# Transformer encoder block: two gated FFNs, mixing layer and cross-attention

A Trainium2 kernel in raw Bass, and a series of changes to it. Each change is traced through the code, then its result is given.

Five engine programs run side by side and are ordered only by counted semaphores. The sync engine streams weight units through the four-slot buffer `raw`; the activation engine makes `w_hi`, the vector engine makes `w_lo`, and the tensor engine multiplies both parts into `acc`, with `w_hi_done`, `w_lo_done` and `w_used` pacing the ring. Between units the tensor engine transposes 512-column chunks (the "fills") from `h`, `stage`, `memq`, `uv` or `vb` into PSUM, and the other two engines split most of them into hi and lo operands, counted by `t_full`, `t_hi` and `t_read`. The vector engine adds each output chunk to the residual and raises `res_done`; sums of squares (`sq_done`) lead to `rstd`, which the GpSimd engine writes and announces on `stat_out`. Small products for the spatial gate, the mixing heads and cross-attention share the PSUM tensor `aux`, counted by `aux_full` and `aux_read`.

## The inputs

The reference program's inputs, by name, type and shape:

~~~text
x: float32 [1, 256, 2048]
mem: float32 [1, 256, 2048]
ffn1_norm: float32 [1, 2048]
ffn1_w_in: float32 [1, 2048, 11264]
ffn1_w_out: float32 [1, 5632, 2048]
mix_norm: float32 [1, 2048]
w_mix_in: float32 [1, 2048, 5120]
ln_v_gain: float32 [1, 1024]
ln_v_bias: float32 [1, 1024]
spatial_w: float32 [1, 8, 128, 128]
spatial_b: float32 [1, 8, 128]
gnorm_a: float32 [1, 1024]
gnorm_b: float32 [1, 1024]
w_mix_out: float32 [1, 2048, 2048]
cross_norm: float32 [1, 2048]
mem_norm: float32 [1, 2048]
w_cq: float32 [1, 2048, 2048]
w_ckv: float32 [1, 2048, 4096]
w_co: float32 [1, 2048, 2048]
ffn2_norm: float32 [1, 2048]
ffn2_w_in: float32 [1, 2048, 11264]
ffn2_w_out: float32 [1, 5632, 2048]
final_norm: float32 [2048]
~~~

## The kernel

This version passes the check below. Parts that the changes do not touch are left out, as marked.

~~~python
from contextlib import ExitStack
import concourse.bass as bass
from concourse import mybir
from concourse.alu_op_type import AluOpType as ALU
P = 128
D = 2048
TOK = 256
FF = 5632
W_GROUP = 1024
HEADS_B = 8
EPS = 1e-6
CH = 512
NT = TOK // P
UK = 2
RING = 4
DC = D // CH
KT = D // P
U8 = KT // UK
FKT = FF // P
U22 = FKT // UK
FJ = FF // CH
FFN1_IN = 0
FFN1_OUT = FFN1_IN + 2 * FJ * U8
MIX_IN = FFN1_OUT + DC * U22
CKV = MIX_IN + 10 * U8
MIX_OUT = CKV + 2 * DC * U8
CQ = MIX_OUT + DC * U8
CO = CQ + DC * U8
FFN2_IN = CO + DC * U8
FFN2_OUT = FFN2_IN + 2 * FJ * U8
UNITS = FFN2_OUT + DC * U22
MIX_COLS = [1024, 1536, 0, 512, 2048, 3072, 2560, 3584, 4096, 4608]
CKV_COLS = [D + CH * c for c in range(DC)] + [CH * c for c in range(DC)]
FILLS = [("x", DC), ("hid1", FJ), ("h1", DC), ("ws", 1), ("mem", DC), ("qk", 4), ("ya0", 1), ("ya1", 1),
         ("ck0", 1), ("yb0", 1), ("ck1", 1), ("yb1", 1), ("ck2", 1), ("ck3", 1),
         ("h2", DC), ("cq", DC), ("h3", DC), ("hid2", FJ)]
PLAIN_FILLS = ("ws", "qk", "ck0", "ck1", "ck2", "ck3", "cq")
AUX = ["gains", "sgu0", "sgu1"]
# ... lines 39 to 41 left out
STATS = ["x", "h1", "ln0", "ln1", "mem", "ya", "yb", "h2", "h3", "out"]
SQUARES = [("x", DC), ("h1", DC), ("mem", DC), ("ya", 2), ("yb", 2), ("h2", DC), ("h3", DC), ("out", DC)]
GAIN_ROWS = [("ffn1_norm", 16), ("mix_norm", 16), ("gnorm_a", 8), ("gnorm_b", 8), ("cross_norm", 16),
             ("mem_norm", 16), ("ffn2_norm", 16), ("spatial_b", 8)]
GAIN_AT = {}
for _name, _rows in GAIN_ROWS:
    GAIN_AT[_name] = sum(r for _, r in GAIN_ROWS[:len(GAIN_AT)])
N_GAINS = sum(r for _, r in GAIN_ROWS)
STAGED = [("qk", 4), ("ck", DC), ("cq", DC)]
RESIDUAL = [("x", 1), ("h1", DC), ("h2", DC), ("h3", DC), ("out", DC)]
VALUES = [("bv", 2), ("cv", DC)]
def number(order, name, k=0):
    n = 0
    for other, count in order:
        if other == name:
            return n + k
        n += count
    raise KeyError(name)
def split_number(name, k=0):
    return number([f for f in FILLS if f[0] not in PLAIN_FILLS], name, k)
Y_FILLS = ["ya0", "ya1", "yb0", "yb1"]
Y_GAINS = [GAIN_AT["gnorm_a"], GAIN_AT["gnorm_a"] + 4, GAIN_AT["gnorm_b"], GAIN_AT["gnorm_b"] + 4]
CO_PAIR = ([(0, u) for u in range(U8 - 2)] + [(1, u) for u in range(U8 - 2)]
           + [(0, U8 - 2), (0, U8 - 1), (1, U8 - 2), (1, U8 - 1)])
def ring_distance(u, after_long):
    if u >= RING or not after_long:
        return RING
    return U22 % RING if u < U22 % RING else U22 % RING + RING
# ... lines 70 to 76 left out
def encoder_block(nc, x, mem, ffn1_norm, ffn1_w_in, ffn1_w_out, mix_norm, w_mix_in, ln_v_gain,
# ... lines 78 to 81 left out
    ACT = mybir.ActivationFunctionType
    AX = mybir.AxisListType.X
# ... lines 84 to 87 left out
    with ctx:
        def sb(name, shape, dt=f32, scope=ctx):
            return scope.enter_context(nc.sbuf_tensor(name, shape, dt))
        def sem(name):
            return ctx.enter_context(nc.semaphore(name))
        h = sb("h", [P, NT, D])
        a_hi = sb("a_hi", [P, KT, TOK], f32r)
        a_lo = sb("a_lo", [P, KT, TOK], f32r)
        b_hi = sb("b_hi", [P, KT, TOK], f32r)
        b_lo = sb("b_lo", [P, KT, TOK], f32r)
        raw = sb("raw", [P, RING, UK, CH])
        w_hi = sb("w_hi", [P, RING, UK, CH], f32r)
        w_lo = sb("w_lo", [P, RING, UK, CH], f32r)
        stage = sb("stage", [P, NT, CH])
        memq = sb("memq", [P, NT, CH])
        junk = sb("junk", [P, NT, CH])
        row_gain = sb("row_gain", [P, 2, W_GROUP])
        ident = sb("ident", [P, P])
        tri = sb("tri", [P, P])
        ones = sb("ones", [P, P])
        gains_raw = sb("gains_raw", [P, P])
        gains = sb("gains", [P, N_GAINS])
        minus_half = sb("minus_half", [P, 8])
        sq = sb("sq", [P, len(STATS), NT, DC])
        tot = sb("tot", [P, len(STATS), 8])
# ... lines 113 to 136 left out
        acc = ctx.enter_context(nc.psum_tensor("acc", [P, 2 * NT, CH], f32))
        tp = ctx.enter_context(nc.psum_tensor("tp", [P, 4, TOK], f32))
        aux = ctx.enter_context(nc.psum_tensor("aux", [P, 2, CH], f32))
# ... lines 140 to 142 left out
        w_lo_done = sem("w_lo_done")
        w_used = sem("w_used")
        t_full = sem("t_full")
        t_hi = sem("t_hi")
        t_read = sem("t_read")
        aux_full = sem("aux_full")
        aux_read = sem("aux_read")
        o_hi = sem("o_hi")
        x_in = [sem(f"x_in{q}") for q in range(DC)]
        gains_in = sem("gains_in")
        ln_in = sem("ln_in")
        ws_in = sem("ws_in")
        mem_in = sem("mem_in")
        fin_in = sem("fin_in")
        consts = sem("consts")
        silu_done = sem("silu_done")
        hid_done = sem("hid_done")
        staged = sem("staged")
        gelu_done = sem("gelu_done")
# ... lines 162 to 174 left out
        sp_masked = sem("sp_masked")
        ex_done = sem("ex_done")
        exp_done = sem("exp_done")
        ex_masked = sem("ex_masked")
        yb_done = sem("yb_done")
        cq_done = sem("cq_done")
        nmax_done = sem("nmax_done")
        prob_exp = sem("prob_exp")
        prob_done = sem("prob_done")
        out_act = sem("out_act")
        out_dve = sem("out_dve")
        out_stored = sem("out_stored")
        act_self = sem("act_self")
        dve_self = sem("dve_self")
        pool_self = sem("pool_self")
        block = ctx.enter_context(nc.Block())
        def stat(name):
            return STATS.index(name)
        def rate(u, length):
            return len(range(u % RING, length, RING))
        @block.sync
        def _(eng):
            def load(w, row, col, first, u, after_long=False, wait=True):
                if wait:
                    eng.wait_ge(w_lo_done, first + (u - ring_distance(u, after_long) + 1))
                src = w[row * UK * P:(row + 1) * UK * P, bass.ds(col, CH)]
                eng.dma_start(raw[:, u % RING], src.rearrange("(k p) n -> p k n", p=P)
                              ).then_inc(w_loaded[u % RING], 16)
            def chunk(w, col, first, after_long=False):
                for u in range(U8):
                    load(w, u, col, first, u, after_long)
            def ffn_in(w, base):
                for u in range(U8):
                    if base == FFN1_IN and u < DC:
                        eng.dma_start(h[:, :, u * CH:(u + 1) * CH],
                                      x[0, :, u * CH:(u + 1) * CH].rearrange("(t p) n -> p t n", p=P)
                                      ).then_inc(x_in[u], 16)
                    load(w, u, 0, base, u, wait=base != FFN1_IN or u >= RING)
                chunk(w, FF, base + U8)
                with eng.Fori(1, FJ) as j:
                    chunk(w, CH * j, base + 2 * U8 * j)
                    chunk(w, CH * j + FF, base + 2 * U8 * j + U8)
            def ffn_out(w, base):
                for u in range(U22):
                    load(w, u, 0, base, u)
                with eng.Fori(1, DC) as n:
                    for u in range(U22):
                        load(w, u, CH * n, base + U22 * n, u, after_long=True)
# ... lines 223 to 245 left out
        def _(eng):
            steps = [0]
            def chain(ins):
                steps[0] += 1
                ins.then_inc(pool_self, 1)
                eng.wait_ge(pool_self, steps[0])
# ... lines 252 to 258 left out
            def rstd_of(name, n):
                k = stat(name)
                eng.wait_ge(stat_in, k + 1)
                eng.tensor_tensor(rstd[:, k, 0:n], tot[:, k, 0:n], minus_half[:, 0:n], ALU.pow
                                  ).then_inc(stat_out, 1)
            def affine(half):
                cols = slice(half * CH, (half + 1) * CH)
                v = uv[:, :, W_GROUP + half * CH:W_GROUP + (half + 1) * CH]
                eng.wait_ge(v_norm, half + 1)
                if half == 0:
                    eng.wait_ge(ln_in, 32)
                for t in range(NT):
                    last = eng.tensor_tensor(v[:, t], v[:, t], row_gain[:, 0, cols], ALU.mult)
                chain(last)
                for t in range(NT):
                    last = eng.tensor_tensor(v[:, t], v[:, t], row_gain[:, 1, cols], ALU.add)
                last.then_inc(v_affine, 1)
            def load_mem(q):
                if q:
                    eng.wait_ge(t_full, number(FILLS, "mem", q - 1) + 1)
                    eng.wait_ge(sq_done, number(SQUARES, "mem", q - 1) + 1)
                eng.dma_start(memq[:], mem[0, :, q * CH:(q + 1) * CH].rearrange("(t p) n -> p t n", p=P)
                              ).then_inc(mem_in, 16)
            rstd_of("x", NT)
            eng.dma_start(row_gain[:, 0], ln_v_gain[0:1, :].broadcast_to([P, W_GROUP])
                          ).then_inc(ln_in, 16)
            eng.dma_start(row_gain[:, 1], ln_v_bias[0:1, :].broadcast_to([P, W_GROUP])
                          ).then_inc(ln_in, 16)
            load_mem(0)
            eng.wait_ge(t_read, number(FILLS, "h1", 2) + 1)
            eng.dma_start(stage[:].rearrange("p t (g s) -> p (t g) s", s=P),
                          spatial_w[0].rearrange("g t s -> t g s")).then_inc(ws_in, 16)
            rstd_of("h1", NT)
            rstd_of("ln0", 8)
            affine(0)
            load_mem(1)
            rstd_of("ln1", 8)
            affine(1)
            load_mem(2)
            load_mem(3)
            eng.wait_ge(v_affine, 2)
            eng.dma_start(row_gain[:].rearrange("p a n -> p (a n)"),
                          final_norm.rearrange("(a n) -> a n", a=1).broadcast_to([P, D])
                          ).then_inc(fin_in, 16)
            rstd_of("mem", NT)
            rstd_of("ya", NT)
            for j in range(4):
                for src, ready, done in ((sp, sp_done, sp_masked), (ex, exp_done, ex_masked)):
# ... lines 307 to 318 left out
        def _(eng):
            steps = [0]
            def chain(ins):
                steps[0] += 1
                ins.then_inc(act_self, 1)
                eng.wait_ge(act_self, steps[0])
            def split(base, n, u, length=U8, after_long=False, wait=True):
                loads = slot_loads(base, u % RING) + u // RING + rate(u, length) * n
                eng.wait_ge(w_loaded[u % RING], 16 * loads + 16)
                if wait:
                    eng.wait_ge(w_used, base + length * n + (u - ring_distance(u, after_long) + 1))
                eng.activation(w_hi[:, u % RING], raw[:, u % RING], ACT.Copy).then_inc(w_hi_done, 1)
            def fill_hi(fill, dst, gain=None, src=tp):
                eng.wait_ge(t_full, fill + 1)
                if gain is None:
                    eng.activation(dst, src[:], ACT.Copy).then_inc(t_hi, 1)
                    return
                for i in range(4):
                    last = eng.activation(dst[:, i], src[:, i], ACT.Copy,
                                          scale=gains[:, bass.ds(gain + i, 1)])
                last.then_inc(t_hi, 1)
            def squares(name, n, src):
                if name != "x" or n > 0:
                    eng.wait_ge(sq_done, number(SQUARES, name) + n)
                for t in range(NT):
                    last = eng.activation(junk[:, t], src[:, t], ACT.Square,
                                          accum_out=sq[:, stat(name), t, bass.ds(n, 1)])
                last.then_inc(sq_done, 1)
            def residual_squares(name, n):
                eng.wait_ge(res_done, number(RESIDUAL, name) + n + 1)
                squares(name, n, h[:, :, bass.ds(CH * n, CH)])
            def to_stage(first, acc_at, rs, free):
                eng.wait_ge(w_used, first + U8)
                eng.wait_ge(t_full, free + 1)
                for t in range(NT):
                    last = eng.activation(stage[:, t], acc[:, NT * acc_at + t], ACT.Copy,
                                          scale=rstd[:, stat(rs), t:t + 1])
                last.then_inc(staged, 1)
            def ffn_in(base, rs, gate_first, hid, first_hi):
                def gate(j, hid_dst):
                    for u in range(U8):
                        split(base, 2 * j, u)
                        if u == 6:
                            fill_hi(number(FILLS, hid) - 1 + j, hid_dst)
                def up(j):
                    for u in range(U8):
                        split(base, 2 * j + 1, u)
                        if u == 3:
                            eng.wait_ge(stat_out, stat(rs) + 1)
                            eng.wait_ge(w_used, base + U8 + 2 * U8 * j)
                            for t in range(NT):
                                last = eng.activation(stage[:, t], acc[:, t], ACT.Silu,
                                                      scale=rstd[:, stat(rs), t:t + 1])
                            last.then_inc(silu_done, 1)
                gate_first()
                up(0)
                with eng.Fori(1, DC + 1) as j:
                    gate(j, first_hi[:, bass.ds(4 * j - 4, 4), :])
                    up(j)
                with eng.Fori(DC + 1, FJ) as j:
                    gate(j, hid_hi[:, bass.ds(4 * j - 4 - KT, 4), :])
                    up(j)
            def ffn_out(base, hid, name, h_hi, gain):
                for u in range(U22):
                    split(base, 0, u, U22)
                    if u == 6:
                        fill_hi(number(FILLS, hid, FJ - 1), hid_hi[:, FKT - KT - 4:FKT - KT])
                with eng.Fori(1, DC) as n:
                    for u in range(U22):
                        split(base, n, u, U22, after_long=True)
                        if u == 4:
                            eng.wait_ge(res_done, number(RESIDUAL, name) + n)
                            squares(name, n - 1, stage[:])
                        if u == 6 and h_hi is not None:
                            fill_hi(number(FILLS, name) - 1 + n,
                                    h_hi[:, bass.ds(4 * n - 4, 4), :], gain - 4 + 4 * n)
            for name, rows in GAIN_ROWS:
                g = gain_dram[name]
                src = g[0] if name == "spatial_b" else g[0].rearrange("(r p) -> r p", p=P)
                eng.dma_start(gains_raw[GAIN_AT[name]:GAIN_AT[name] + rows, :], src
                              ).then_inc(gains_in, 16)
            def first_gate_of_x():
                eng.wait_ge(aux_read, AUX.index("gains") + 1)
                at = {0: [0], 2: [1], 4: [2], 5: [3]}
                for u in range(U8):
                    for q in at.get(u, []):
                        fill_hi(number(FILLS, "x", q), a_hi[:, 4 * q:4 * q + 4],
                                GAIN_AT["ffn1_norm"] + 4 * q, src=(tp, aux4)[q % 2])
                    split(FFN1_IN, 0, u, wait=u >= RING)
                    if u >= RING:
                        squares("x", u - RING, h[:, :, (u - RING) * CH:(u - RING + 1) * CH])
# ... lines 410 to 480 left out
            def exponentials(head):
                eng.wait_ge(nmax_done, head + 1)
                for t in range(NT):
                    last = eng.activation(prob[:, t], aux4[:, t], ACT.Exp, bias=nmax[:, t:t + 1],
                                          accum_out=esum[:, t:t + 1])
                last.then_inc(prob_exp, 1)
            def head_out_hi(head):
                eng.wait_ge(aux_full, AUX.index(f"o{head}") + 1)
                eng.activation(a_hi[:, 4 * head:4 * head + 4], aux4, ACT.Copy).then_inc(o_hi, 1)
# ... lines 490 to 547 left out
        def _(eng):
            steps = [0]
            def chain(ins):
                steps[0] += 1
                ins.then_inc(dve_self, 1)
                eng.wait_ge(dve_self, steps[0])
            def split(u, count):
                eng.wait_ge(w_hi_done, count + 1)
                eng.tensor_tensor(w_lo[:, u % RING], raw[:, u % RING], w_hi[:, u % RING].bitcast(f32),
                                  ALU.subtract).then_inc(w_lo_done, 1)
            def fill_lo(split_fill, dst, hi, gain=None, src=tp):
                eng.wait_ge(t_hi, split_fill + 1)
                if gain is None:
                    eng.tensor_tensor(dst, src[:], hi.bitcast(f32), ALU.subtract).then_inc(t_read, 1)
                    return
                for i in range(4):
                    last = eng.scalar_tensor_tensor(
                        out=dst[:, i], in0=src[:, i], scalar=gains[:, bass.ds(gain + i, 1)],
                        in1=hi[:, i].bitcast(f32), op0=ALU.mult, op1=ALU.subtract)
                last.then_inc(t_read, 1)
            def fill_copy(fill, dst, scale=1.0):
                eng.wait_ge(t_full, fill + 1)
                eng.tensor_scalar(dst, tp[:], scale, None, ALU.mult).then_inc(t_read, 1)
            def residual(done, acc_at, n, scale=1.0):
                eng.wait_ge(w_used, done)
                cols = h[:, :, bass.ds(CH * n, CH)]
                eng.scalar_tensor_tensor(out=cols, in0=acc[:, bass.ds(NT * acc_at, NT), :], scalar=scale,
                                         in1=cols, op0=ALU.mult, op1=ALU.add).then_inc(res_done, 1)
# ... lines 576 to 588 left out
            def ffn_in(base, rs, gate_first, hid, first_hi, first_lo):
                def hidden(j):
                    eng.wait_ge(silu_done, silus[base] + 1 + j)
                    eng.wait_ge(w_used, base + 2 * U8 + 2 * U8 * j)
                    for t in range(NT):
                        last = eng.scalar_tensor_tensor(
                            out=stage[:, t], in0=acc[:, NT + t], scalar=rstd[:, stat(rs), t:t + 1],
                            in1=stage[:, t], op0=ALU.mult, op1=ALU.mult)
                    last.then_inc(hid_done, 1)
                def gate(j, hi, lo):
                    for u in range(U8):
                        split(u, base + 2 * U8 * j + u)
                        if u == 3:
                            hidden(j - 1)
                        if u == 6:
                            fill_lo(split_number(hid) - 1 + j, lo, hi)
                def up(j):
                    for u in range(U8):
                        split(u, base + 2 * U8 * j + U8 + u)
                        if u == 0 and isinstance(j, int) and rs == "x":
                            mean_square("x", DC, D)
                gate_first()
                up(0)
                with eng.Fori(1, DC + 1) as j:
                    gate(j, first_hi[:, bass.ds(4 * j - 4, 4), :], first_lo[:, bass.ds(4 * j - 4, 4), :])
                    up(j)
                with eng.Fori(DC + 1, FJ) as j:
                    gate(j, hid_hi[:, bass.ds(4 * j - 4 - KT, 4), :],
                         hid_lo[:, bass.ds(4 * j - 4 - KT, 4), :])
                    up(j)
                return hidden
            silus = {FFN1_IN: 0, FFN2_IN: FJ}
            def ffn_out(base, hidden, hid, name, hi, lo, gain):
                for u in range(U22):
                    split(u, base + u)
                    if u == 3:
                        hidden(FJ - 1)
                    if u == 6:
                        fill_lo(split_number(hid, FJ - 1), hid_lo[:, FKT - KT - 4:FKT - KT],
                                hid_hi[:, FKT - KT - 4:FKT - KT])
                if name == "out":
                    eng.wait_ge(fin_in, 16)
                with eng.Fori(1, DC) as n:
                    for u in range(U22):
                        split(u, base + U22 * n + u)
                        if u == 3:
                            eng.wait_ge(w_used, base + U22 * n)
                            eng.scalar_tensor_tensor(
                                out=stage[:], in0=acc[:, bass.ds(NT * ((n - 1) % 2), NT), :], scalar=0.5,
                                in1=h[:, :, bass.ds(CH * n - CH, CH)], op0=ALU.mult, op1=ALU.add
                                ).then_inc(res_done, 1)
                        if u == 5:
                            eng.wait_ge(res_done, number(RESIDUAL, name) + n)
                            cols = h[:, :, bass.ds(CH * n - CH, CH)]
                            if hi is not None:
                                eng.tensor_scalar(cols, stage[:], 1.0, None, ALU.mult)
                            for t in range(NT if hi is None else 0):
                                eng.tensor_tensor(cols[:, t:t + 1], stage[:, t:t + 1],
                                                  final_gain[:, :, bass.ds(CH * n - CH, CH)], ALU.mult)
                        if u == 6 and hi is not None:
                            fill_lo(split_number(name) - 1 + n, lo[:, bass.ds(4 * n - 4, 4), :],
                                    hi[:, bass.ds(4 * n - 4, 4), :], gain - 4 + 4 * n)
            eng.wait_ge(aux_full, AUX.index("gains") + 1)
            eng.tensor_copy(gains[:], aux[:, 0, 0:N_GAINS]).then_inc(aux_read, 1)
            eng.sem_inc(res_done, 1)
            def first_gate_of_x():
                at = {0: [0], 2: [1], 4: [2], 5: [3]}
                for u in range(U8):
                    for q in at.get(u, []):
                        fill_lo(split_number("x", q), a_lo[:, 4 * q:4 * q + 4],
                                a_hi[:, 4 * q:4 * q + 4], GAIN_AT["ffn1_norm"] + 4 * q,
                                src=(tp, aux4)[q % 2])
                    split(u, u)
            hidden = ffn_in(FFN1_IN, "x", first_gate_of_x, "hid1", b_hi, b_lo)
# ... lines 663 to 676 left out
            def apply_v(half):
                v = uv[:, :, W_GROUP + half * CH:W_GROUP + (half + 1) * CH]
                k = stat(f"ln{half}")
                eng.wait_ge(stat_out, k + 1)
                for t in range(NT):
                    for g in range(4):
# ... lines 683 to 687 left out
            def gate_half(half):
                eng.wait_ge(aux_full, AUX.index(f"sgu{half}") + 1)
                eng.wait_ge(gelu_done, 3 + half)
                for g in range(4):
# ... lines 692 to 801 left out
            def row_maxima(head):
                eng.wait_ge(aux_full, AUX.index(f"s{head}") + 1)
                chain(eng.tensor_reduce(out=nmax[:], in_=aux4[:, 0:NT], axis=AX, op=ALU.max))
                eng.tensor_scalar(nmax[:], nmax[:], -1.0, None, ALU.mult).then_inc(nmax_done, 1)
            def normalise(head):
                eng.wait_ge(prob_exp, head + 1)
                chain(eng.reciprocal(esum[:], esum[:]))
                for t in range(NT):
                    last = eng.tensor_scalar(prob[:, t], prob[:, t], esum[:, t:t + 1], None, ALU.mult)
                chain(last)
                eng.sem_inc(prob_done, 1)
                eng.sem_inc(aux_read, 1)
            def copy_prob_t(head):
                eng.wait_ge(aux_full, AUX.index(f"pt{head}") + 1)
                eng.tensor_copy(prob_t[:], aux4[:, 2:4]).then_inc(aux_read, 1)
            def head_out_lo(head):
                eng.wait_ge(o_hi, head + 1)
                g = 4 * head
                eng.tensor_tensor(a_lo[:, g:g + 4], aux4, a_hi[:, g:g + 4].bitcast(f32), ALU.subtract
                                  ).then_inc(aux_read, 1)
            def copy_q_t(head):
                eng.wait_ge(t_full, number(FILLS, "cq", head) + 1)
                chain(eng.tensor_scalar(cq_t[:], tp[:], float(CH) ** -0.5, None, ALU.mult))
                eng.sem_inc(cq_done, 1)
                eng.sem_inc(t_read, 1)
            for c in range(DC):
                first = CQ + U8 * c
                for u in range(U8):
                    split(u, first + u)
                    if u == 0 and c >= 2:
                        row_maxima(c - 2)
                    if u == 2 and c >= 2:
                        normalise(c - 2)
                    if u == 3 and c >= 2:
                        copy_prob_t(c - 2)
                    if u == 4 and c >= 2:
                        head_out_lo(c - 2)
                    if u == 3 and c == 0:
                        residual(first, 1, DC - 1)
                    if u == 6 and c == 0:
                        mean_square("h2", DC, D)
                        fill_lo(split_number("h2", 3), b_lo[:, 12:16], b_hi[:, 12:16],
                                GAIN_AT["cross_norm"] + 12)
                    if u == 6 and c >= 1:
                        copy_q_t(c - 1)
            for u in range(2 * U8):
                split(u, CO + u)
                if u % U8 == 0:
                    row_maxima(2 + u // U8)
                if u % U8 == 2:
                    normalise(2 + u // U8)
                if u % U8 == 3:
                    copy_prob_t(2 + u // U8)
                if u % U8 == 4:
                    head_out_lo(2 + u // U8)
                if u == 6:
                    copy_q_t(3)
            for c in range(2, DC):
                for u in range(U8):
# ... lines 861 to 882 left out
            residual(UNITS, 1, DC - 1, 0.5)
            eng.wait_ge(res_done, number(RESIDUAL, "out", DC - 1) + 1)
            for t in range(NT):
                last = eng.tensor_tensor(stage[:, t], h[:, t, D - CH:D], final_gain[:, 0, D - CH:D],
                                         ALU.mult)
            mean_square("out", DC, D)
            eng.wait_ge(stat_out, stat("out") + 1)
            for n in range(DC):
                src = stage[:, 1] if n == DC - 1 else h[:, 1, n * CH:(n + 1) * CH]
                eng.tensor_scalar(h[:, 1, n * CH:(n + 1) * CH], src, rstd[:, stat("out"), 1:2], None,
                                  ALU.mult).then_inc(out_dve, 1)
        @block.tensor
        def _(eng):
# ... lines 896 to 908 left out
            def unit_d(first, u, hi, lo, acc_at):
                products(first + u, u % RING,
                         lambda i: (hi[:, UK * u + i], lo[:, UK * u + i]), acc_at, u == 0, u == U8 - 1)
            def fill(srcs, dst=tp):
                for k in range(4):
                    for t in range(NT):
                        last = eng.transpose(dst[:, k, t * P:(t + 1) * P], srcs(k, t), ident[:])
                last.then_inc(t_full, 1)
            def from_stage(k, t):
                return stage[:, t, k * P:(k + 1) * P]
            def ffn_in(base, hi, lo, gate_first, hid):
                def up(j):
                    if not isinstance(j, int):
                        eng.wait_ge(hid_done, silus[base] + j)
                    for u in range(U8):
                        unit_d(base + 2 * U8 * j + U8, u, hi, lo, 1)
                gate_first()
                up(0)
                with eng.Fori(1, FJ) as j:
                    eng.wait_ge(silu_done, silus[base] + j)
                    for u in range(U8):
                        unit_d(base + 2 * U8 * j, u, hi, lo, 0)
                        if u == 2:
                            eng.wait_ge(hid_done, silus[base] + j)
                            eng.wait_ge(t_read, number(FILLS, hid) - 1 + j)
                            fill(from_stage)
                    up(j)
            silus = {FFN1_IN: 0, FFN2_IN: FJ}
            def ffn_out(base, in_base, hi, lo, hid, name, transposed):
                def k_tile(k):
                    return (hi[:, k], lo[:, k]) if k < KT else (hid_hi[:, k - KT], hid_lo[:, k - KT])
                def unit(n, u, acc_at):
                    products(base + U22 * n + u, u % RING, lambda i: k_tile(UK * u + i), acc_at,
                             u == 0, u == U22 - 1)
                eng.wait_ge(silu_done, silus[in_base] + FJ)
                for u in range(U22):
                    if u == U22 - 2:
                        eng.wait_ge(t_read, number(FILLS, hid, FJ - 1) + 1)
                    unit(0, u, 0)
                    if u == 2:
                        eng.wait_ge(hid_done, silus[in_base] + FJ)
                        eng.wait_ge(t_read, number(FILLS, hid, FJ - 1))
                        fill(from_stage)
                with eng.Fori(1, DC) as n:
                    eng.wait_ge(res_done, number(RESIDUAL, name) - 1 + n)
                    for u in range(U22):
                        unit(n, u, n % 2)
                        if u == 2 and transposed:
                            eng.wait_ge(res_done, number(RESIDUAL, name) + n)
                            eng.wait_ge(t_read, number(FILLS, name) - 1 + n)
                            fill(from_stage)
            def fill_h(name, res, n):
                eng.wait_ge(res_done, number(RESIDUAL, res, n) + 1)
                eng.wait_ge(t_read, number(FILLS, name, n))
                fill(lambda k, t: h[:, t, CH * n + k * P:CH * n + (k + 1) * P])
            def fill_stage(name, k, count):
                eng.wait_ge(staged, count)
                eng.wait_ge(t_read, number(FILLS, name, k))
                fill(from_stage)
            eng.wait_ge(consts, 2)
            eng.wait_ge(gains_in, 16 * len(GAIN_ROWS))
            eng.transpose(aux[:, 0, 0:N_GAINS], gains_raw[0:N_GAINS, :], ident[0:N_GAINS, 0:N_GAINS]
                          ).then_inc(aux_full, 1)
            def fill_x(q):
                eng.wait_ge(x_in[q], 16)
                if q == 1:
                    eng.wait_ge(aux_read, AUX.index("gains") + 1)
                if q >= 2:
                    eng.wait_ge(t_read, number(FILLS, "x", q - 2) + 1)
                fill(lambda k, t: h[:, t, CH * q + k * P:CH * q + (k + 1) * P], (tp, aux4)[q % 2])
            def first_gate_of_x():
                fill_x(0)
                fill_x(1)
                for u in range(U8):
                    if u in (2, 3):
                        fill_x(u)
                    if u % 2 == 0:
                        eng.wait_ge(t_read, number(FILLS, "x", u // 2) + 1)
                    unit_d(FFN1_IN, u, a_hi, a_lo, 0)
            ffn_in(FFN1_IN, a_hi, a_lo, first_gate_of_x, "hid1")
            ffn_out(FFN1_OUT, FFN1_IN, b_hi, b_lo, "hid1", "h1", True)
            for c in range(10):
                first = MIX_IN + U8 * c
                if c == 0:
                    eng.wait_ge(res_done, number(RESIDUAL, "h1", 2) + 1)
                if c == 1:
                    eng.wait_ge(res_done, number(RESIDUAL, "h1", 3) + 1)
                if 2 <= c <= 5:
                    eng.wait_ge(gelu_done, c - 1)
                if 6 <= c:
                    eng.wait_ge(staged, number(STAGED, "qk", c - 6) + 1)
                for u in range(U8):
                    if c == 0 and u % 2 == 0:
                        eng.wait_ge(t_read, number(FILLS, "h1", u // 2) + 1)
                    unit_d(first, u, a_hi, a_lo, c % 2)
                    if u == 1 and 4 <= c <= 5:
# ... lines 1005 to 1007 left out
                        if half == 0:
                            eng.wait_ge(ws_done, 1)
                            eng.wait_ge(t_read, number(FILLS, "x", 3) + 1)
                        for g in range(4):
                            at = W_GROUP + (4 * half + g) * P
                            last = eng.matmul(aux4[:, g].rearrange("p (t c) -> p t c", t=NT),
                                              ws_t[:, 4 * half + g], uv[:, :, at:at + P],
                                              start=True, stop=True)
                        last.then_inc(aux_full, 1)
                    if u == 2 and c == 0:
                        fill_h("h1", "h1", DC - 1)
                    if u == 2 and c == 1:
                        eng.wait_ge(ws_in, 16)
                        eng.wait_ge(t_read, number(FILLS, "ws"))
                        ws = stage[:].rearrange("p t (g s) -> p (t g) s", s=P)
                        fill(lambda k, t: ws[:, 2 * k + t])
                    if u == 2 and 5 <= c <= 8:
                        fill_stage("qk", c - 5, number(STAGED, "qk", c - 5) + 1)
                    if u == 4 and 1 <= c <= 4:
                        eng.wait_ge(mem_in, 16 * c)
                        eng.wait_ge(t_read, number(FILLS, "mem", c - 1))
                        fill(lambda k, t: memq[:, t, k * P:(k + 1) * P])
            for c in range(2 * DC):
# ... lines 1031 to 1035 left out
                for u in range(U8):
                    if c == 0 and u % 2 == 0:
                        eng.wait_ge(t_read, number(FILLS, "mem", u // 2) + 1)
                    unit_d(first, u, b_hi, b_lo, c % 2)
                    if u == 1 and c < 4:
                        if c % 2 == 0:
                            eng.wait_ge(t_read, number(FILLS, "qk", 3) + 1)
                        eng.wait_ge(aux_read, AUX.index(f"z{c}"))
                        for a in range(2):
                            q_t, k_t = qk_t[:, 2 * c + a], qk_t[:, HEADS_B + 2 * c + a]
                            eng.matmul(aux[:, a, 0:TOK], k_t[:, 0:P], q_t, start=True, stop=True)
                            last = eng.matmul(aux[:, a, TOK:384], k_t[:, P:TOK], q_t[:, P:TOK],
                                              start=True, stop=True)
                        last.then_inc(aux_full, 1)
                    if u == 4 and c < 4:
                        eng.wait_ge(sp_masked, c + 1)
                        eng.wait_ge(aux_read, AUX.index(f"cum{c}"))
                        for a in range(2):
                            eng.matmul(aux[:, a, 0:TOK], tri[:], sp[:, a, 0:TOK], start=True, stop=False)
                            eng.matmul(aux[:, a, P:TOK], ones[:], sp[:, a, TOK:384], start=False,
                                       stop=True)
                            last = eng.matmul(aux[:, a, TOK:384], tri[:], sp[:, a, TOK:384], start=True,
                                              stop=True)
                        last.then_inc(aux_full, 1)
                    if u == 7 and c < 4:
                        eng.wait_ge(ex_masked, c + 1)
# ... lines 1062 to 1064 left out
                        for a in range(2):
# ... lines 1066 to 1070 left out
                            last = eng.matmul(mixed[:, a, 1], ex[:, a, TOK:384], vb[:, 1, head],
                                              start=False, stop=True)
                        last.then_inc(aux_full, 1)
                    if (c, u) in ((0, 2), (0, 5)):
                        k0 = 0 if u == 2 else 4
                        eng.wait_ge(ya_done, 3)
                        eng.wait_ge(t_read, number(FILLS, Y_FILLS[k0 // 4]))
                        fill(lambda k, t: uv[:, t, (k0 + k) * P:(k0 + k + 1) * P])
                    if (c, u) in ((5, 5), (6, 5)):
                        k0 = 0 if c == 5 else 4
                        eng.wait_ge(yb_done, 5)
                        eng.wait_ge(t_read, number(FILLS, Y_FILLS[2 + k0 // 4]))
                        fill(lambda k, t: vb[:, t, (k0 + k) * P:(k0 + k + 1) * P])
                    if u == 2 and c > DC:
                        k = c - DC - 1
                        fill_stage(f"ck{k}", 0, number(STAGED, "ck", k) + 1)
            for c in range(DC):
# ... lines 1088 to 1090 left out
                else:
                    eng.wait_ge(res_done, number(RESIDUAL, "h2", c - 2) + 1)
                for u in range(U8):
                    if c == 0 and u % 2 == 0:
                        eng.wait_ge(t_read, number(FILLS, Y_FILLS[u // 2]) + 1)
                    unit_d(first, u, a_hi, a_lo, c % 2)
                    if u == 2 and c == 0:
# ... lines 1098 to 1100 left out
            def scores(head):
                eng.wait_ge(cq_done, head + 1)
                eng.wait_ge(aux_read, AUX.index(f"s{head}"))
                for t in range(NT):
                    for k in range(4):
                        last = eng.matmul(aux4[:, t], cq_t[:, k, t * P:(t + 1) * P],
                                          mem_k[:, 4 * head + k], start=k == 0, stop=k == 3)
                last.then_inc(aux_full, 1)
            def transpose_probs(head):
                eng.wait_ge(prob_done, head + 1)
                for m in range(NT):
                    for t in range(NT):
                        last = eng.transpose(aux4[:, 2 + m, t * P:(t + 1) * P],
                                             prob[:, t, m * P:(m + 1) * P], ident[:])
                last.then_inc(aux_full, 1)
            def head_out(head):
                eng.wait_ge(aux_read, AUX.index(f"o{head}"))
                for k in range(4):
                    col = head * CH + k * P
                    for m in range(NT):
                        last = eng.matmul(aux4[:, k], mem_v[:, m, col:col + P], prob_t[:, m],
                                          start=m == 0, stop=m == NT - 1)
                last.then_inc(aux_full, 1)
            for c in range(DC):
                first = CQ + U8 * c
                if c < 2:
                    eng.wait_ge(res_done, number(RESIDUAL, "h2", 2 + c) + 1)
                else:
                    eng.wait_ge(staged, number(STAGED, "cq", c - 2) + 1)
                for u in range(U8):
                    if c == 0 and u % 2 == 0:
                        eng.wait_ge(t_read, number(FILLS, "h2", u // 2) + 1)
                    unit_d(first, u, b_hi, b_lo, c % 2)
                    if u == 0 and c >= 2:
                        head_out(c - 2)
                    if u == 2 and c == 0:
                        fill_h("h2", "h2", DC - 1)
                    if u == 2 and c >= 1:
                        fill_stage("cq", c - 1, number(STAGED, "cq", c - 1) + 1)
                    if u == 4 and c >= 1:
                        scores(c - 1)
                    if u == 7 and c >= 1:
                        transpose_probs(c - 1)
            eng.wait_ge(staged, number(STAGED, "cq", 2) + 1)
# ... lines 1145 to 1161 left out
            for c in range(2, DC):
                eng.wait_ge(res_done, number(RESIDUAL, "h3", c - 2) + 1)
                for u in range(U8):
                    unit_d(CO + U8 * c, u, a_hi, a_lo, c % 2)
                    if (c, u) in ((2, 1), (2, 4), (3, 2)):
                        fill_h("h3", "h3", {(2, 1): 0, (2, 4): 1, (3, 2): 2}[c, u])
            def first_gate_of_h3():
                eng.wait_ge(res_done, number(RESIDUAL, "h3", 2) + 1)
                for u in range(U8):
                    if u % 2 == 0:
                        eng.wait_ge(t_read, number(FILLS, "h3", u // 2) + 1)
                    unit_d(FFN2_IN, u, b_hi, b_lo, 0)
                    if u == 2:
                        fill_h("h3", "h3", DC - 1)
            ffn_in(FFN2_IN, b_hi, b_lo, first_gate_of_h3, "hid2")
            ffn_out(FFN2_OUT, FFN2_IN, a_hi, a_lo, "hid2", "out", False)
INPUTS = ["x", "mem", "ffn1_norm", "ffn1_w_in", "ffn1_w_out", "mix_norm", "w_mix_in", "ln_v_gain",
          "ln_v_bias", "spatial_w", "spatial_b", "gnorm_a", "gnorm_b", "w_mix_out", "cross_norm",
          "mem_norm", "w_cq", "w_ckv", "w_co", "ffn2_norm", "ffn2_w_in", "ffn2_w_out", "final_norm"]
def kernel(**inputs):
# ... lines 1182 to 1186 left out
    for name in INPUTS:
        a = np.ascontiguousarray(inputs[name])
        arrays["in_" + name] = a
        args.append(nc.dram_tensor("in_" + name, a.shape, mybir.dt.from_np(a.dtype),
                                   kind="ExternalInput").ap())
    out = nc.dram_tensor("out_h", (1, TOK, D), mybir.dt.float32, kind="ExternalOutput").ap()
# ... lines 1193 to 1196 left out
~~~

## The check

Each version is built for the chip and then run in the instruction-level simulator with its race detector on. The run must end, and the outputs must be finite and agree with the reference within bounds. A version can fail by a data race (a PSUM bank conflict among them), a semaphore race, a deadlock, NaN or inf, wrong values, a read of memory that it has not written, or a refusal by the build. The simulator fills memory that was never written with NaN and refuses most reads of bytes that still belong to an earlier tile.

## Change 1, to the kernel above

~~~diff
--- before.py
+++ after.py
@@ -48,7 +48,7 @@
     GAIN_AT[_name] = sum(r for _, r in GAIN_ROWS[:len(GAIN_AT)])
 N_GAINS = sum(r for _, r in GAIN_ROWS)
 STAGED = [("qk", 4), ("ck", DC), ("cq", DC)]
-RESIDUAL = [("x", 1), ("h1", DC), ("h2", DC), ("h3", DC), ("out", DC)]
+RESIDUAL = [("h1", DC), ("h2", DC), ("h3", DC), ("out", DC)]
 VALUES = [("bv", 2), ("cv", DC)]
 def number(order, name, k=0):
     n = 0
@@ -285,7 +285,7 @@
             eng.dma_start(row_gain[:, 1], ln_v_bias[0:1, :].broadcast_to([P, W_GROUP])
                           ).then_inc(ln_in, 16)
             load_mem(0)
-            eng.wait_ge(t_read, number(FILLS, "h1", 2) + 1)
+            eng.wait_ge(t_full, number(FILLS, "hid1", FJ - 1) + 1)
             eng.dma_start(stage[:].rearrange("p t (g s) -> p (t g) s", s=P),
                           spatial_w[0].rearrange("g t s -> t g s")).then_inc(ws_in, 16)
             rstd_of("h1", NT)
@@ -650,7 +650,6 @@
                                     hi[:, bass.ds(4 * n - 4, 4), :], gain - 4 + 4 * n)
             eng.wait_ge(aux_full, AUX.index("gains") + 1)
             eng.tensor_copy(gains[:], aux[:, 0, 0:N_GAINS]).then_inc(aux_read, 1)
-            eng.sem_inc(res_done, 1)
             def first_gate_of_x():
                 at = {0: [0], 2: [1], 4: [2], 5: [3]}
                 for u in range(U8):
@@ -1131,8 +1130,8 @@
                     if c == 0 and u % 2 == 0:
                         eng.wait_ge(t_read, number(FILLS, "h2", u // 2) + 1)
                     unit_d(first, u, b_hi, b_lo, c % 2)
-                    if u == 0 and c >= 2:
-                        head_out(c - 2)
+                    if u == 0 and c == 3:
+                        head_out(0)
                     if u == 2 and c == 0:
                         fill_h("h2", "h2", DC - 1)
                     if u == 2 and c >= 1:
~~~

The change drops "x" from `RESIDUAL` with its `sem_inc`, makes the `spatial_w` load into `stage` wait on `t_full` of the last "hid1" fill, and calls `head_out(0)` only in the last `CQ` chunk. Two things are to be checked: whether every use of `stage` in the first `ffn_out` is ordered against that load, and whether each `aux_read` count awaited by `scores` is reached.

The last "hid1" fill is number 14, after four "x" fills and ten others, so the load now starts at `t_full` >= 15. The tensor engine reaches 15 in the first `ffn_out`, with the fill at `u == 2` ahead of its `Fori`. Inside that loop, for n = 1, 2 and 3, the vector engine writes `out=stage[:]` at `u == 3` behind `eng.wait_ge(w_used, base + U22 * n)`. The landing of the load is counted by `ws_in`, and the tensor engine awaits that count at chunk 1 of the MIX loop, after `ffn_out`. The DMA and the vector engine therefore write the same bytes of `stage` with no order between them. That is a data race, and on a chip it could mix weights into the residual.

In the CQ loop the vector engine calls `head_out_lo(0)` at `c == 2`, behind `eng.wait_ge(o_hi, head + 1)`. The tensor engine now issues `scores(1)` in that chunk and `head_out(0)` only at `c == 3`, so `aux` is no longer filled in the order in which `aux_read` is raised. This second fault lies several stages later, so the race on `stage` is met first.

Verdict: it fails with a data race.

Result: the version failed with a data race.

~~~text
RaceCondition: Single-core race (core 0)
WRITE(stage) without proper synchronization with prior op WRITE(stage) that updates ws_in to 16, but this WRITE only waited on ws_in >= 0. The prior op is SDMA packets on SWDGE queue 0 (qPoolDynamic) engines 0,1,2,3,4,5,6,7,8,9,10,11,12,13,14,15 (#3 on engine 0).
Prior Instruction I-1357 :  PL DMACopy wait:S[t_full]>=15 out=[dt.float32@stage_set:[[1024, 128], [128, 8], [1, 128]]] in=[dt.float32@in_spatial_w_set:[[128, 128], [16384, 8], [1, 128]]] queue=qPoolDynamic mode=Copy oob_is_err=True cce_op=AluOpType.bypass single_packet=False ant_dge_precooked=False  update:S[ws_in]+=16
[cut]
~~~

## Change 2, to the kernel above

~~~diff
--- before.py
+++ after.py
@@ -48,7 +48,7 @@
     GAIN_AT[_name] = sum(r for _, r in GAIN_ROWS[:len(GAIN_AT)])
 N_GAINS = sum(r for _, r in GAIN_ROWS)
 STAGED = [("qk", 4), ("ck", DC), ("cq", DC)]
-RESIDUAL = [("x", 1), ("h1", DC), ("h2", DC), ("h3", DC), ("out", DC)]
+RESIDUAL = [("h1", DC), ("h2", DC), ("h3", DC), ("out", DC)]
 VALUES = [("bv", 2), ("cv", DC)]
 def number(order, name, k=0):
     n = 0
@@ -181,6 +181,7 @@
         nmax_done = sem("nmax_done")
         prob_exp = sem("prob_exp")
         prob_done = sem("prob_done")
+        last_done = sem("last_done")
         out_act = sem("out_act")
         out_dve = sem("out_dve")
         out_stored = sem("out_stored")
@@ -290,11 +291,11 @@
                           spatial_w[0].rearrange("g t s -> t g s")).then_inc(ws_in, 16)
             rstd_of("h1", NT)
             rstd_of("ln0", 8)
+            load_mem(1)
             affine(0)
-            load_mem(1)
             rstd_of("ln1", 8)
+            load_mem(2)
             affine(1)
-            load_mem(2)
             load_mem(3)
             eng.wait_ge(v_affine, 2)
             eng.dma_start(row_gain[:].rearrange("p a n -> p (a n)"),
@@ -650,7 +651,6 @@
                                     hi[:, bass.ds(4 * n - 4, 4), :], gain - 4 + 4 * n)
             eng.wait_ge(aux_full, AUX.index("gains") + 1)
             eng.tensor_copy(gains[:], aux[:, 0, 0:N_GAINS]).then_inc(aux_read, 1)
-            eng.sem_inc(res_done, 1)
             def first_gate_of_x():
                 at = {0: [0], 2: [1], 4: [2], 5: [3]}
                 for u in range(U8):
~~~

The change drops "x" from `RESIDUAL` with its matching `sem_inc`, declares a semaphore `last_done`, and issues `load_mem(1)` and `load_mem(2)` ahead of `affine(0)` and `affine(1)`. Two things are to be checked: whether every `res_done` wait still names the increment of the residual it needs, and whether the `load_mem` waits on `t_full` and `sq_done` can be met before the following `affine` has run.

Without "x", `number(RESIDUAL, "h1")` is 0 and every later name is lower by one; the `sem_inc` that supplied that one is gone too. Sixteen residuals remain, and the last wait, `number(RESIDUAL, "out", DC - 1) + 1`, is 16. In the first `ffn_out` the tensor engine waits for `-1 + n`: 0 at n = 1, where no "h1" residual is needed, and 1 at n = 2, where residual 0 has freed its half of `acc`. Each wait still names its residual.

`load_mem(1)` needs `t_full` >= 21 and `sq_done` >= 9; `load_mem(2)` needs 22 and 10. The tensor engine makes fills 20 and 21 at `u == 4` of MIX chunks 1 and 2. The output of `affine` feeds the gate matmuls of chunks 4 and 5.

In the kernel above, the fills of chunks 2 and 3 also wait for `mem_in` 32 and 48, so the loads, and with them counts 9 and 10 of `sq_done`, already come before chunk 4. The loads can thus be issued before any gate product exists, and each `affine` follows in time.

Verdict: it passes the check.

Result: the version passed the check.

## Change 3, on top of change 2

~~~diff
--- before.py
+++ after.py
@@ -181,7 +181,6 @@
         nmax_done = sem("nmax_done")
         prob_exp = sem("prob_exp")
         prob_done = sem("prob_done")
-        last_done = sem("last_done")
         out_act = sem("out_act")
         out_dve = sem("out_dve")
         out_stored = sem("out_stored")
@@ -291,11 +290,11 @@
                           spatial_w[0].rearrange("g t s -> t g s")).then_inc(ws_in, 16)
             rstd_of("h1", NT)
             rstd_of("ln0", 8)
+            affine(0)
             load_mem(1)
-            affine(0)
             rstd_of("ln1", 8)
+            affine(1)
             load_mem(2)
-            affine(1)
             load_mem(3)
             eng.wait_ge(v_affine, 2)
             eng.dma_start(row_gain[:].rearrange("p a n -> p (a n)"),
@@ -985,6 +984,10 @@
                     if u % 2 == 0:
                         eng.wait_ge(t_read, number(FILLS, "x", u // 2) + 1)
                     unit_d(FFN1_IN, u, a_hi, a_lo, 0)
+                eng.wait_ge(gains_in, 16 * len(GAIN_ROWS[1:]))
+                eng.wait_ge(t_read, number(FILLS, "x", 3) + 1)
+                eng.transpose(aux[:, 0, 0:N_GAINS], gains_raw[0:N_GAINS, :], ident[0:N_GAINS, 0:N_GAINS]
+                              ).then_inc(aux_full, 1)
             ffn_in(FFN1_IN, a_hi, a_lo, first_gate_of_x, "hid1")
             ffn_out(FFN1_OUT, FFN1_IN, b_hi, b_lo, "hid1", "h1", True)
             for c in range(10):
@@ -1047,7 +1050,7 @@
                             last = eng.matmul(aux[:, a, TOK:384], k_t[:, P:TOK], q_t[:, P:TOK],
                                               start=True, stop=True)
                         last.then_inc(aux_full, 1)
-                    if u == 4 and c < 4:
+                    if u == 5 and c < 4:
                         eng.wait_ge(sp_masked, c + 1)
                         eng.wait_ge(aux_read, AUX.index(f"cum{c}"))
                         for a in range(2):
~~~

The change removes `last_done`, restores the `affine` and `load_mem` order, repeats the `gains_raw` transpose into `aux` after the first gate, and moves the `cum` matmuls from unit 4 to unit 5. Two things are to be checked: whether each later `aux_full` wait still counts the matmul its reader needs, and whether the moved `cum` matmuls keep every engine's waits satisfiable.

`AUX` begins "gains", "sgu0", "sgu1", and a reader waits for `aux_full` at its index plus one. The first gains transpose raises the count to 1. The repeated transpose waits for `t_read` >= 4, so `aux` is free when it writes, but its `.then_inc(aux_full, 1)` raises the count to 2. `gate_half(0)` waits for exactly `AUX.index("sgu0") + 1`, which is 2, so this wait is met long before the gate matmuls of MIX chunk 4. Its other wait, `gelu_done` >= 3, is the one the tensor engine itself passes on entering that chunk.

Each `aux4[:, g]` holds 2 x 128 fp32 values, 1 KiB, so g = 0 and g = 1 share one 2 KiB bank. The vector engine may read g = 0 while the tensor engine writes g = 1 there. The Trainium skill's PSUM page says that two engines on one bank and quadrant collide, and that the hardware does not arbitrate.

Moving the `cum` matmuls to unit 5 keeps them between those of units 1 and 7. That loop follows all ten MIX chunks, so the unordered access to `aux` comes first.

Verdict: it fails with a data race.

Result: the version failed with a data race.

~~~text
PsumBankConflict: PSUM bank conflict (core 0): DVE READ(aux) and the earlier PE WRITE(aux) both use PSUM bank 6, partitions 0-31, and nothing orders them: the earlier instruction is PE instruction #3764 and engine DVE is only synchronized with PE instructions through #3762. Two engines may not access one 2048-byte PSUM bank within the same 32-partition quadrant at the same time, reads included and whether or not their bytes overlap (here partitions 0-127 on PE and 0-127 on DVE): the bank is one single-ported RAM per partition and the hardware does not arbitrate. On trn2 the NEFF runs to completion and NRT reports TRAINIUM_NC_ERROR_TYPE_PSUM_COLLISION (NRT_EXEC_COMPLETED_WITH_ERR, code 1004), a colliding read can return corrupted data and a colliding Activation or DVE write is mostly dropped; measured for every pairing of a PE write, an Activation read or write and a DVE read or write in one block, clean across quadrants and across banks. Order the two with a semaphore wait, or put them on different banks. (neuron-cc's scheduler fences such pairs, in a pass concourse does not run; Tile serializes the accesses to each PSUM bank.)
[cut]
~~~

## Change 4, on top of change 2

~~~diff
--- before.py
+++ after.py
@@ -100,7 +100,7 @@
         w_lo = sb("w_lo", [P, RING, UK, CH], f32r)
         stage = sb("stage", [P, NT, CH])
         memq = sb("memq", [P, NT, CH])
-        junk = sb("junk", [P, NT, CH])
+        junk = sb("junk", [P, CH])
         row_gain = sb("row_gain", [P, 2, W_GROUP])
         ident = sb("ident", [P, P])
         tri = sb("tri", [P, P])
@@ -181,7 +181,6 @@
         nmax_done = sem("nmax_done")
         prob_exp = sem("prob_exp")
         prob_done = sem("prob_done")
-        last_done = sem("last_done")
         out_act = sem("out_act")
         out_dve = sem("out_dve")
         out_stored = sem("out_stored")
@@ -286,16 +285,16 @@
             eng.dma_start(row_gain[:, 1], ln_v_bias[0:1, :].broadcast_to([P, W_GROUP])
                           ).then_inc(ln_in, 16)
             load_mem(0)
-            eng.wait_ge(t_read, number(FILLS, "h1", 2) + 1)
+            eng.wait_ge(t_full, number(FILLS, "hid1", FJ - 1) + 1)
             eng.dma_start(stage[:].rearrange("p t (g s) -> p (t g) s", s=P),
                           spatial_w[0].rearrange("g t s -> t g s")).then_inc(ws_in, 16)
             rstd_of("h1", NT)
             rstd_of("ln0", 8)
+            affine(0)
             load_mem(1)
-            affine(0)
             rstd_of("ln1", 8)
+            affine(1)
             load_mem(2)
-            affine(1)
             load_mem(3)
             eng.wait_ge(v_affine, 2)
             eng.dma_start(row_gain[:].rearrange("p a n -> p (a n)"),
@@ -339,10 +338,8 @@
                                           scale=gains[:, bass.ds(gain + i, 1)])
                 last.then_inc(t_hi, 1)
             def squares(name, n, src):
-                if name != "x" or n > 0:
-                    eng.wait_ge(sq_done, number(SQUARES, name) + n)
                 for t in range(NT):
-                    last = eng.activation(junk[:, t], src[:, t], ACT.Square,
+                    last = eng.activation(junk[:], src[:, t], ACT.Square,
                                           accum_out=sq[:, stat(name), t, bass.ds(n, 1)])
                 last.then_inc(sq_done, 1)
             def residual_squares(name, n):
@@ -365,13 +362,13 @@
                     for u in range(U8):
                         split(base, 2 * j + 1, u)
                         if u == 3:
-                            eng.wait_ge(stat_out, stat(rs) + 1)
                             eng.wait_ge(w_used, base + U8 + 2 * U8 * j)
                             for t in range(NT):
                                 last = eng.activation(stage[:, t], acc[:, t], ACT.Silu,
                                                       scale=rstd[:, stat(rs), t:t + 1])
                             last.then_inc(silu_done, 1)
                 gate_first()
+                eng.wait_ge(stat_out, stat(rs) + 1)
                 up(0)
                 with eng.Fori(1, DC + 1) as j:
                     gate(j, first_hi[:, bass.ds(4 * j - 4, 4), :])
@@ -642,7 +639,7 @@
                             eng.wait_ge(res_done, number(RESIDUAL, name) + n)
                             cols = h[:, :, bass.ds(CH * n - CH, CH)]
                             if hi is not None:
-                                eng.tensor_scalar(cols, stage[:], 1.0, None, ALU.mult)
+                                eng.tensor_copy(cols, stage[:])
                             for t in range(NT if hi is None else 0):
                                 eng.tensor_tensor(cols[:, t:t + 1], stage[:, t:t + 1],
                                                   final_gain[:, :, bass.ds(CH * n - CH, CH)], ALU.mult)
@@ -1131,8 +1128,8 @@
                     if c == 0 and u % 2 == 0:
                         eng.wait_ge(t_read, number(FILLS, "h2", u // 2) + 1)
                     unit_d(first, u, b_hi, b_lo, c % 2)
-                    if u == 0 and c >= 2:
-                        head_out(c - 2)
+                    if u == 0 and c == 3:
+                        head_out(0)
                     if u == 2 and c == 0:
                         fill_h("h2", "h2", DC - 1)
                     if u == 2 and c >= 1:
~~~

The change shrinks `junk`, drops the `sq_done` wait in `squares`, hoists the `stat_out` wait above `up(0)`, retimes the `spatial_w` load, uses `tensor_copy`, and calls `head_out(0)` only at `c == 3`. Two things are to be checked: whether `mean_square("x", DC, D)` can run before the activation engine's `up(0)` splits, and whether every head's `head_out` is issued in the order that `aux_read` waits assume.

The activation engine reaches the hoisted wait, `stat_out` >= 1, after eight splits, with `w_hi_done` at 8. `rstd_of("x", NT)` raises that count after `stat_in` >= 1. Its input comes from `mean_square("x", DC, D)`, which the vector engine issues in `up(0)` after a split that waits for `w_hi_done` >= 9. The ninth split stands behind the hoisted wait, so the circle closes.

`head_out_lo(0)` is still issued at `c == 2`, while `head_out(0)` now comes at `c == 3`, after `scores(1)`. That order is broken too, as is the `spatial_w` load, which may write `stage` during the first `ffn_out`.

All of these come later than `first_gate_of_x`, which calls `squares` at `u == 4`. Its two trips, t = 0 and t = 1, both write the whole of `junk[:]`, and only the last one raises `sq_done`; no wait stands between them. The skill's ScalarE page says that back-to-back ACTIVATEs overlap. The second write is unordered against the first, which is a data race on `junk`. `squares` keeps only the separate `sq` columns, so the values that it keeps do not depend on `junk`.

Verdict: it fails with a data race.

Result: the version failed with a data race.

~~~text
RaceCondition: Single-core race (core 0)
WRITE(junk) without proper synchronization with prior op WRITE(junk) which is Activation instruction #26, but this WRITE is only synchronized with Activation instructions through #14.
Prior Instruction I-1461 : ACT Activation out=[dt.float32@junk_set:[[512, 128], [1, 512]], dt.float32@sq_set:[[80, 128], [1, 1]]] in=[dt.float32@h_set:[[4096, 128], [1, 512]], 0, 1, 0] func=ActivationFunctionType.Square 
Current Instruction I-1462 : ACT Activation out=[dt.float32@junk_set:[[512, 128], [1, 512]], dt.float32@sq_set+4:[[80, 128], [1, 1]]] in=[dt.float32@h_set+2048:[[4096, 128], [1, 512]], 0, 1, 0] func=ActivationFunctionType.Square  update:S[sq_done]++1
~~~

## Change 5, on top of change 2

~~~diff
--- before.py
+++ after.py
@@ -181,7 +181,6 @@
         nmax_done = sem("nmax_done")
         prob_exp = sem("prob_exp")
         prob_done = sem("prob_done")
-        last_done = sem("last_done")
         out_act = sem("out_act")
         out_dve = sem("out_dve")
         out_stored = sem("out_stored")
@@ -291,11 +290,11 @@
                           spatial_w[0].rearrange("g t s -> t g s")).then_inc(ws_in, 16)
             rstd_of("h1", NT)
             rstd_of("ln0", 8)
+            affine(0)
             load_mem(1)
-            affine(0)
             rstd_of("ln1", 8)
+            affine(1)
             load_mem(2)
-            affine(1)
             load_mem(3)
             eng.wait_ge(v_affine, 2)
             eng.dma_start(row_gain[:].rearrange("p a n -> p (a n)"),
@@ -365,7 +364,6 @@
                     for u in range(U8):
                         split(base, 2 * j + 1, u)
                         if u == 3:
-                            eng.wait_ge(stat_out, stat(rs) + 1)
                             eng.wait_ge(w_used, base + U8 + 2 * U8 * j)
                             for t in range(NT):
                                 last = eng.activation(stage[:, t], acc[:, t], ACT.Silu,
~~~

The change removes `last_done`, restores the `affine` and `load_mem` order, and deletes the `stat_out` wait before the `Silu` activations in `up`. Two things are to be checked: whether the `Silu` read of `rstd` is still ordered after the write by `rstd_of` for both "x" and "h3", and whether the read of `rstd` in `hidden` is ordered by its `silu_done` and `w_used` waits.

`Silu` in `up` takes `scale=rstd[:, stat(rs), t:t + 1]`. The writer is the GpSimd engine in `rstd_of`, which waits for `stat_in` and raises `stat_out` on completion. For "x" the vector engine issues `mean_square("x", DC, D)` after the first split of its `up(0)`, and the GpSimd write follows that. The activation engine reaches `Silu` at `u == 3` of `up(0)`. The waits left on its way are those of `split`, on `w_loaded` and `w_used`, and `eng.wait_ge(w_used, base + U8 + 2 * U8 * j)`, which is 8 here. They count weight loads and tensor products. The deleted line was the one that counted the `rstd` write, so the read is unordered against it, and `Silu` may take a scale not yet written. The same `up` serves "h3", whose wait for `stat_out` >= 9 is gone too.

`hidden` waits for `silu_done` and `w_used`. `silu_done` used to carry the `stat_out` order along with it, and now says only that `Silu` ended, so the vector read of `rstd` loses its order as well. It follows `Silu`, so the data race is met at `Silu` first.

Verdict: it fails with a data race.

Result: the version failed with a data race.

~~~text
RaceCondition: Single-core race (core 0)
READ(rstd) without proper synchronization with prior op WRITE(rstd) which is Pool instruction #11, but this READ is only synchronized with Pool instructions through #9.
Prior Instruction I-1352 :  PL TensorTensor wait:S[stat_in]>=1 out=[dt.float32@rstd_set:[[80, 128], [1, 2]]] in=[dt.float32@tot_set:[[80, 128], [1, 2]], dt.float32@minus_half_set:[[8, 128], [1, 2]]] op=AluOpType.pow  update:S[stat_out]++1
Current Instruction I-1499 : ACT Activation wait:S[w_used]>=8 out=[dt.float32@stage_set:[[1024, 128], [1, 512]]] in=[dt.float32@acc_set:[[2048, 128], [1, 512]], 0, dt.float32@rstd_set:[[80, 128], [1, 1]], 0] func=ActivationFunctionType.Silu 
~~~
